# A change to a kernel

A Trainium2 kernel in raw Bass. Each change is traced through the code before it is run; then its result is given, and at the end why.

## The inputs

From the reference program:

~~~python
D_MODEL = 1024
BATCH = 1
SEQ = 512
DEPTH = 1
CHUNK = 64
N_PREV_CHUNKS = 8
BAND_CHUNKS = N_PREV_CHUNKS + 1
N_HEADS = 16
HEAD_DIM = 64
D_ATTN = N_HEADS * HEAD_DIM
D_CONV = D_MODEL
CONV_WIDTH = 3
MAX_REL = 256
D_FF = 4 * D_MODEL
N_BRANCHES = 2
EPS = 1e-6
NEG_INF = -1e30
DEPTH_2 = 2
F32 = jnp.float32
N_MIXERS = 4
GRID_W = 64
MEM_LEN = 256
NORM_EPS = 1e-6
ATT_HEADS = 16
ATT_KV_HEADS = 4
ATT_HEAD_DIM = D_MODEL // ATT_HEADS
ATT_Q_W = ATT_HEADS * ATT_HEAD_DIM
ATT_KV_W = ATT_KV_HEADS * ATT_HEAD_DIM
ROPE_THETA = 10000.0
WINDOW = 128
ATT_BLOCK = 128
NA_ROWS_MAX = 8
NA_COLS = 16
NA_QCOLS = 16
NA_KCOLS = NA_QCOLS + NA_COLS
X_HEADS = 4
X_HEAD_DIM = 128
X_W = X_HEADS * X_HEAD_DIM
HG_KEY_DIM = 128
HG_HEADS = D_MODEL // HG_KEY_DIM
HG_VAL_DIM = D_MODEL // HG_HEADS
HG_W = HG_HEADS * HG_KEY_DIM
HG_CHUNK = 16
SSM_INNER = 2 * D_MODEL
SSM_HEAD_DIM = 64
SSM_HEADS = SSM_INNER // SSM_HEAD_DIM
SSM_GROUPS = 8
SSM_HEADS_PER_GROUP = SSM_HEADS // SSM_GROUPS
def setup_inputs(seed=0):
    out = dict(first_inputs(seed))
    for name, value in second_inputs(seed + 1).items():
        if name != "x":
            out[name + "_2"] = value
    return out
def setup_inputs(seed=0):
    import zlib
    import numpy as np
    out = dict(_drawn_inputs(seed))
    spreads = {}
    factors = {'q_norm_g': 8.0,
     'k_norm_g': 8.0,
     'conv_b': 4.901,
     'b_gate': 8.0,
     'mem_norm_g_2': 4.602,
     'a_sink_2': 8.0,
     'b_lb_logits_2': 60.632,
     'ffn_conv_b_2': 4.283,
     'b_norm_g_2': 8.0}
    for name, (base, spread) in spreads.items():
        noise = np.random.default_rng([zlib.crc32(name.encode()), seed]).standard_normal(out[name].shape)
        drawn = base * np.exp(spread * noise) if base else spread * noise
        out[name] = jnp.asarray(drawn.astype(out[name].dtype))
    for name, factor in factors.items():
        out[name] = (out[name] * factor).astype(out[name].dtype)
    return out
~~~

## The kernel

This version passes the check below. Parts that the changes do not touch are left out, as marked.

~~~python
import itertools
from contextlib import ExitStack
import numpy as np
import concourse.bass as bass
from concourse import mybir
F32 = mybir.dt.float32
F32R = mybir.dt.float32r
ALU = mybir.AluOpType
ACT = mybir.ActivationFunctionType
P = 128
T = 512
D = 1024
DT = D // P
BLOCKS = T // P
# ... lines 15 to 17 left out
RING = 6
SLOT_TILES = 8
BANKS = 4
# ... lines 21 to 23 left out
TURN = 4
P_BUFS = 2 * TURN
EXT_W = 640
MEM = 256
KV_HEADS = 4
X_HEADS = 4
FF2 = 2816 // P
HG_HEADS, HG_CHUNK = 8, 16
CHUNKS = T // HG_CHUNK
BLOCK_CHUNKS = P // HG_CHUNK
TOKENS = ["q0", "q1", "k0", "k1", "v0", "v1"]
PLACED = {"conv": [0, 1] * 12, "a_in": [1, 2, 3, 0, 6, 1, 2, 3, 0, 1, 2, 3, 0, 1, 0, 1],
          "memk0": [0, 1, 0, 1], "memv0": [0, 1], "memk1": [0, 1, 0, 1], "memv1": [0, 1], "last1": [4, 5, 6, 7]}
WIDE = {"up0": (6,), "ffn_in0": (4, 5, 6), "ffn_in1": (4, 5, 6), "a_out": (4,), "b_in": (6, 5), "b_out": (4,)}
# ... lines 38 to 72 left out
        self.name, self.cbs, self.kt = name, cbs, kt
        self.first_slot, self.first_cb, self.prev = first_slot, first_cb, prev
        self.slots = cbs * kt // SLOT_TILES
        self.lead = name in LEAD
        self.free = None
    def made(self, c):
        if self.lead and c < BANKS:
            return self.first_slot + BANKS * self.kt // SLOT_TILES
        if self.kt % SLOT_TILES == 0:
            return c * (self.kt // SLOT_TILES) + self.first_slot + self.kt // SLOT_TILES
        return self.first_slot + ((c + 1) * self.kt - 1) // SLOT_TILES + 1
def place_accumulators(stages, names):
    last, turn = {}, 0
    for name in names:
        st = stages[name]
        st.banks, st.before = [], []
# ... lines 89 to 103 left out
        self.eng, self.own, self.count, self.last = eng, own, {}, None
    def wait(self):
        if self.last is not None:
            self.eng.wait_ge(*self.last)
    def __call__(self, ins, sem=None):
        sem = self.own if sem is None else sem
        ins.then_inc(sem, 1)
        self.count[sem] = self.count.get(sem, 0) + 1
        self.last = (sem, self.count[sem])
        return self.last
def f32(ap):
    return ap.bitcast(F32)
class Joined:
    def __init__(self, first, tiles, second):
        self.first, self.tiles, self.second = first, tiles, second
    def __getitem__(self, index):
        _, k, cols = index
        return self.first[:, k, cols] if k < self.tiles else self.second[:, k - self.tiles, cols]
class Unit:
    def __init__(self, q, k, width, bias, scale, sink, v, out_part, out_cols, last, dst, bank, blocks, at=0, heads_bias=None):
        self.q, self.k, self.width, self.bias, self.scale, self.sink = q, k, width, bias, scale, sink
        self.first = 3 * P - width if sink else 0
        self.v, self.out_part, self.out_cols, self.last, self.dst = v, out_part, out_cols, last, dst
        self.heads_bias, self.bank, self.at, self.blocks = heads_bias, bank, at, blocks
def build(nc, stream, x_in, mem_in, consts_in, rope_in, params_in, masks_in, ext_in, out):
    stages = {}
    slot = cb = 0
    prev = None
    for name, cbs, kt in STAGES:
# ... lines 133 to 138 left out
    with ExitStack() as ctx:
        def sem(name):
            return ctx.enter_context(nc.semaphore(name))
        KB = 1024
# ... lines 143 to 146 left out
        w_lo = sb("w_lo", [RING, SLOT_TILES, P], 0, F32R)
        w_hi = sb("w_hi", [RING, SLOT_TILES, P], 24 * KB, F32R)
        x_res = sb("x_res", [DT, T], 48 * KB)
        h_hi = sb("h_hi", [DT, T], 64 * KB, F32R)
        h_lo = sb("h_lo", [DT, T], 80 * KB, F32R)
        consts = sb("consts", [CONST_W], 96 * KB)
        at = 96 * KB + -(-4 * CONST_W // 32) * 32
# ... lines 154 to 157 left out
        small = {}
# ... lines 159 to 167 left out
        at = (at + 511) // 512 * 512
        ROPE_AT = at
        rope = sb("rope", [2, T], at)
        ffn_tmp = sb("ffn_tmp", [2, T], at)
        at += 4 * KB
        rstd_in = sb("rstd_in", [T], at)
# ... lines 174 to 178 left out
        square = ar("square", [2, T], 70)
        x_squares = ar("x_squares", [DT, T], 0)
        rms = ar("rms", [T], 74)
        rstd = ar("rstd", [T], 56)
# ... lines 183 to 207 left out
        o_lo2 = ar("o_lo2", [12, T], 0, F32R)
        o_hi2 = ar("o_hi2", [12, T], 24, F32R)
        o_hi3 = Joined(ar("o_hi_x", [X_HEADS - 1, T], 84, F32R), X_HEADS - 1,
                       Joined(ar("o_hi_x3", [1, T], 24, F32R), 1, sb("o_hi_heads", [HG_HEADS, T], 80 * KB, F32R)))
# ... lines 212 to 219 left out
        y_all = sb("y_all", [DT, T], 64 * KB)
        hid_hi = ar("hid_hi", [FF2, T], 0, F32R)
        hid_lo = ar("hid_lo", [FF2, T], 44, F32R)
# ... lines 223 to 238 left out
        def const(name, n=P):
            c = CONST_COLS[name]
            return consts[:, c:c + n]
        def param(name, i=0):
            c = PARAM_COLS[name]
            return params[:, c + i:c + i + 1]
        acc = [ctx.enter_context(nc.psum_tensor(f"acc{i}", [P, T], F32)) for i in range(BANKS)]
        ps_s = [ctx.enter_context(nc.psum_tensor(f"ps_s{i}", [P, T], F32)) for i in range(2)]
        ps_t = ctx.enter_context(nc.psum_tensor("ps_t", [P, T], F32))
        ps_o = ctx.enter_context(nc.psum_tensor("ps_o", [P, T], F32))
# ... lines 249 to 261 left out
        split_made = sem("split_made")
        slot_done = sem("slot_done")
        for s in stages.values():
            s.free = sem(f"free_{s.name}")
        place_accumulators(stages, [name for name, _, _ in STAGES if name not in TOKENS])
        banks = [*acc, *ps_s, ps_o, ps_t]
        SCORE_BANKS = [4, 5, 2, 3]
# ... lines 269 to 272 left out
        h_ready = sem("h_ready")
        x_hi_made = sem("x_hi_made")
# ... lines 275 to 285 left out
        hid_ready = sem("hid_ready")
        x_ready = sem("x_ready")
# ... lines 288 to 294 left out
        u_hi_made = sem("u_hi_made")
        hid_made = sem("hid_made")
        hid_hi_made = sem("hid_hi_made")
# ... lines 298 to 303 stand in the diff
        vt_done = sem("vt_done")
        v_ready = sem("v_ready")
        rope_half = sem("rope_half")
        s_ready = sem("s_ready")
        s_used = sem("s_used")
# ... lines 309 to 313 left out
        o_taken = sem("o_taken")
# ... lines 315 to 372 left out
        for layer in range(2):
# ... lines 374 to 394 left out
        after = lambda turn_: turn_ + (turn_ % TURN != TURN - 1)
# ... lines 396 to 399 left out
        HEAD_TILES = [0, 8, 18, 26, 36, 40]
# ... lines 401 to 403 left out
        def token_free(i):
            before = [j for j in range(i) if TOKEN_BANKS[j] == TOKEN_BANKS[i]]
            return (stages[TOKENS[before[-1] // BLOCKS]].free, before[-1] % BLOCKS + 1) if before else None
        def token_made(i):
            g, b = divmod(i, BLOCKS)
# ... lines 409 to 414 stand in the diff
        ACT_SLOTS = range(stages["b_in"].first_slot + 11, stages["b_out"].first_slot + 7)
        block = ctx.enter_context(nc.Block())
        @block.sync
        def _(sp):
            sp.dma_start(w_raw[:, 0, :], stream[0]).then_inc(loaded[0], 16)
            for i, part in enumerate(map(slice, X_CUTS[:-1], X_CUTS[1:])):
                sp.dma_start(x_res[:, part, :], x_in[:, part, :]).then_inc(x_loaded[i], 16)
# ... lines 422 to 431 left out
            for b in range(BLOCKS):
                for first in (0, DT // 2):
                    cols, tiles = slice(b * P, (b + 1) * P), slice(first, first + DT // 2)
# ... lines 435 to 461 left out
            for name, tiles in {"ffn_in0": 4 * DT, "b_in": 5 * DT, "ffn_in1": 6 * DT}.items():
# ... lines 463 to 468 left out
        def _(pe):
            n = {"sq": 0, "y": 0, "rms": 0, "v": 0, "unit": 0, "o": 0, "copied": 0, "h": 0, "x": 0}
            t_free = []
            def out_free():
                if n["copied"]:
                    pe.wait_ge(o_copied, n["copied"])
                if n["o"]:
                    pe.wait_ge(o_taken, n["o"])
# ... lines 477 to 480 left out
            def three_passes(st, ps, s, t, x_hi, x_lo, k, cols, done=1):
                hi, lo = w_hi[:, s, t, :], w_lo[:, s, t, :]
                nc.tensor.matmul(ps, hi, x_hi[:, k, 0:cols], start=(k == 0), stop=False)
                nc.tensor.matmul(ps, hi, x_lo[:, k, 0:cols], start=False, stop=False)
# ... lines 485 to 490 stand in the diff
                    pe.wait_ge(before.free, i + 1)
                elif st.name == "conv":
                    pe.wait_ge(stages["v1"].free, c + 3)
                elif st.name == "gate":
                    pe.wait_ge(s_used, n["unit"])
                elif c == BANKS and st.name not in ("a_out", "b_out"):
                    pe.wait_ge(s_used, n["unit"])
                    out_free()
            def products(st, c, x_hi, x_lo, ready=None):
                bank_free(st, c)
                for k in range(st.kt):
                    tile = c * st.kt + k
                    if tile % SLOT_TILES == 0:
                        pe.wait_ge(split_made, st.first_slot + tile // SLOT_TILES + 1)
                    if ready is not None:
                        ready(k)
                    three_passes(st, banks[st.banks[c]][:], (st.first_slot + tile // SLOT_TILES) % RING,
                                 tile % SLOT_TILES, x_hi, x_lo, k, T)
            def lead_step(st, k, x_hi, x_lo, cols=T, done=1):
                for c in range(BANKS):
                    tile = k * BANKS + c
                    if k == 0:
                        bank_free(st, c)
                    if tile % SLOT_TILES == 0:
# ... lines 515 to 539 stand in the diff
                for tile in range(first, end):
                    c, k = divmod(tile, st.kt)
                    if k == 0:
# ... lines 543 to 552 stand in the diff
                else:
                    for j in range(body):
                        products(st, j, x_hi, x_lo, ready if j == 0 else None)
                for c in range(body, st.cbs):
                    block_at(st, c, x_hi, x_lo)
            def waits_for(sem_, first):
                return lambda k: pe.wait_ge(sem_, first + k + 1)
# ... lines 560 to 564 left out
                nc.tensor.matmul(ps_t[:, 0:cols], ones, sq[:, n["sq"] % sq.shape[1], 0:cols],
                                 start=(i == 0), stop=(i == tiles - 1)).then_inc(sq_used, 1)
# ... lines 567 to 575 left out
                nc.tensor.matmul(ps_t[:, 0:cols], const("ones"), rstd_in[:, 0:cols], start=True, stop=True).then_inc(x_summed, 1)
# ... lines 577 to 584 left out
                    mm = nc.tensor.transpose(ps_t[:, b * P:(b + 1) * P], src[:, b * P:(b + 1) * P], const("ident"))
# ... lines 586 to 604 left out
                            mm = nc.tensor.transpose(ps_t[:, cols], src[:, b * P:(b + 1) * P], const("ident"))
# ... lines 606 to 612 left out
                        mm = nc.tensor.transpose(ps_t[:, b * P:(b + 1) * P], src[:, b * P:(b + 1) * P], const("ident"))
# ... lines 614 to 692 left out
                        mm = nc.tensor.transpose(ps_t[:, b * P:(b + 1) * P], rms[:, b * P:(b + 1) * P], const("ident"))
                    mm.then_inc(rms_turned, 1)
            def turn_tokens(g, at):
                if at in (2, 4, 6, 8):
# ... lines 697 to 700 left out
                    for c in range(BANKS):
                        cols = slice(c * P, (c + 1) * P)
                        mm = nc.tensor.transpose(ps_t[:, cols], qk_tok[:, i % 2, cols], const("ident"))
# ... lines 704 to 719 left out
            for c in range(st.cbs):
                if c % 2 == 0:
                    products(st, c, o_hi1, o_lo1, ready=waits_for(o_ready, 0) if c == 0 else None)
                else:
                    products(st, c, y_hi, y_lo, ready=waits_for(y_ready, 0) if c == 1 else None)
            looped(stages["out"], 4, h_hi, h_lo, ready=waits_for(m_ready, 0))
            for half in range(2):
# ... lines 727 to 763 stand in the diff
                for b in blocks:
                    cols = slice(b * P, (b + 1) * P)
                    if s == 0 and st.name == "last0":
                        bank_free(st, b)
                    for half in range(2):
                        k = 2 * s + half
                        if b == 0 and st.name == "last0":
                            pe.wait_ge(hid_ready, FF2 + k + 1)
# ... lines 772 to 775 left out
                        mm = nc.tensor.matmul(out_, hid_hi[:, k, cols], lo, start=False, stop=(k == st.kt - 1))
# ... lines 777 to 780 left out
            def last_turn(b):
                for half in range(2):
                    bank = banks[stages["last0"].banks[2 * (b % 2) + half]]
# ... lines 784 to 788 left out
                    for i in range(DT // 2):
                        mm = nc.tensor.transpose(bank[:, i * P:(i + 1) * P], last_o[:, b % 2, half, i * P:(i + 1) * P], const("ident"))
                    mm.then_inc(last_turned, 1)
            def last_blocks():
# ... lines 793 to 799 left out
                        last_slot(st, s, [b])
                    if b:
                        last_turn(b - 1)
# ... lines 803 to 809 stand in the diff
                block_tiles(st, (BANKS + 1) * DT + DT // 2, (BANKS + 2) * DT, h_hi, h_lo)
                for c in range(BANKS + 2, st.cbs):
                    block_at(st, c, h_hi, h_lo)
                n["h"] += DT
                if layer:
# ... lines 815 to 830 stand in the diff
                if k == 6:
                    n["rms"] += 1
                    n["x"] += 1
                    take_t(rms_ready, n["rms"])
                    pe.wait_ge(x_total, n["x"])
                    nc.tensor.matmul(ps_t[:, 0:MEM], const("ones"), mem_sq[:, 0, 0:MEM], start=True, stop=True)
                    for b in range(MEM // P):
                        mm = nc.tensor.matmul(ps_t[:, MEM + b:MEM + b + 1], mem_sq[:, 0, b * P:(b + 1) * P], const("ones")[:, 0:1],
                                              start=True, stop=True)
                    mm.then_inc(x_summed, 1)
# ... lines 841 to 882 left out
            def out_lead(k):
                pe.wait_ge(o_ready, DT + k + 1)
                if k == 0:
                    pe.wait_ge(s_used, len(units1) + X_FIRST)
# ... lines 887 to 892 left out
            pe.wait_ge(s_used, n["unit"])
            lead_tiles = BANKS * st.kt
            block_tiles(st, lead_tiles, lead_tiles + 4, o_hi2, o_lo2)
# ... lines 896 to 905 stand in the diff
                    first = (X_HEADS + 5 * h) * DT
                    at, end = first + HEAD_TILES[j], first + HEAD_TILES[j + 1]
                    if j == 2 and h > 1:
                        block_tiles(st, at, at + 4, h_hi, h_lo)
# ... lines 910 to 965 left out
                    mm = nc.tensor.transpose(ps_t[:, b * P:(b + 1) * P], hg_block_k[d][:, b * P:(b + 1) * P], const("ident"))
# ... lines 967 to 980 left out
                nc.tensor.matmul(ps_t[:], const("ones"), ffn_tmp[:, 0, :], start=True, stop=True).then_inc(sq_used, 1)
# ... lines 982 to 1026 left out
            head_out(HG_HEADS - 1)
            block_tiles(st, lead_tiles, lead_tiles + 3, o_hi3, o_lo2)
            head_sum(HG_HEADS - 1)
# ... lines 1030 to 1036 stand in the diff
            n = {"sq": 0, "y": 0, "rms": 0, "unit": 0, "rstd": 0, "x": 0, "next": 0}
            def squared(src, cols=T, sq=square):
                bufs = sq.shape[1]
                if n["sq"] >= bufs:
                    act.wait_ge(sq_used, n["sq"] - bufs + 1)
                nc.scalar.activation(sq[:, n["sq"] % bufs, 0:cols], src, ACT.Square).then_inc(sq_ready, 1)
                n["sq"] += 1
            def post_norm(st, sq=square):
                for i in range(DT):
                    if i < 3:
                        act.wait_ge(sq_used, n["sq"])
                    else:
# ... lines 1049 to 1062 stand in the diff
                    act.wait_ge(rms_used, n["rms"])
                nc.scalar.activation(dst[:, 0:cols], ps_t[:, 0:cols], ACT.Sqrt, scale=scale, bias=eps).then_inc(rms_ready, 1)
                n["rms"] += 1
            def x_half(i, gain, dst=None):
                nc.scalar.activation(h_hi[:, i, :] if dst is None else dst, x_res[:, i, :], ACT.Copy, scale=gain(i)).then_inc(x_hi_made, 1)
            def x_square(i, dst=None):
                if dst is None:
                    if i >= 2:
                        act.wait_ge(x_sq_used, (DT - 1) * (n["x"] // DT - 1) + i - 1)
                    dst = square[:, i % 2, :]
                nc.scalar.activation(dst, x_res[:, i, :], ACT.Square).then_inc(x_sq, 1)
                n["x"] += 1
            def x_root():
                root(n["x"] // DT, 1.0 / D, small["eps_d"][:], summed=x_summed)
# ... lines 1077 to 1092 left out
                def take(i):
                    u, b = units[i], (u0 + i) % TURN
                    act.wait_ge(pt_made, u0 + i + 1)
                    if u0 + i >= TURN:
                        act.wait_ge(pv_done, u0 + i // TURN * TURN)
                    nc.scalar.activation(p_t[:, b, turned(i):turned(i) + u.width], ps_t[:, 0:u.width], ACT.Copy).then_inc(pt_ready, 1)
# ... lines 1099 to 1195 left out
            for i in range(2 * HALF):
# ... lines 1197 to 1199 left out
                if i == HALF:
                    act.wait_ge(slot_done, stages["down0"].made(DT - 1))
                act.wait_ge(u_squared, i + 1)
                nc.scalar.activation(u_hi[:, i % HALF, :], t_, ACT.Copy).then_inc(u_hi_made, 1)
# ... lines 1204 to 1206 left out
            def gelus(layer):
                for i in range(FF2):
                    act.wait_ge(conv_ready, layer * FF2 + i + 1)
                    t_ = ffn_tmp[:, i % 2, :]
# ... lines 1211 to 1230 stand in the diff
                x_square(i)
            act.wait_ge(mem_loaded, 16)
            for i in range(DT // 2):
                nc.scalar.activation(mem_sq[:, i, :], mem[:, 2 * i:2 * i + 2, :].rearrange("p a n -> p (a n)"), ACT.Square).then_inc(x_sq, 2)
# ... lines 1235 to 1238 left out
            for i in range(10):
# ... lines 1240 to 1243 left out
                for a in range(0, P, quarter):
                    b = a + quarter if a % HEAD_DIM == 0 else a - quarter
                    nc.scalar.activation(ps_s[i % 2][a:a + quarter, :], banks[st.banks[i]][b:b + quarter, :], ACT.Copy,
                                         scale=-size if b > a else size).then_inc(rope_half, 1)
            def mem_halves(tiles):
                for i in tiles:
                    nc.scalar.activation(mem_hi[:, i, :], mem[:, i, :], ACT.Copy, scale=param("mem_g", i)).then_inc(x_hi_made, 1)
            def take_memory(layer):
                st_ = stages[f"memv{layer}"]
                act.wait_ge(slot_done, st_.first_slot + st_.slots)
                for b in range(MEM // P):
                    nc.scalar.activation(mem_v[layer][:, b, :], banks[st_.banks[b]][:], ACT.Copy,
                                         scale=small["rstd_mem"][:, MEM + b:MEM + b + 1]).then_inc(st_.free, 1)
            also = {2 * i: lambda i=i: mem_halves([i]) for i in range(DT)}
            for layer in range(2):
# ... lines 1259 to 1268 stand in the diff
                if 0 <= h < HG_HEADS:
                    act.wait_ge(st.free, X_HEADS + 5 * h + j + 1)
                    t_ = hg_in[h % 2][:, j, :]
                    nc.scalar.activation(t_, t_, func).then_inc(done, 1)
# ... lines 1273 to 1278 left out
            def head_logs(h):
                for d in range(2):
# ... lines 1281 to 1283 left out
                    nc.scalar.activation(f_, f_, ACT.Ln, scale=small["one_less"][:, i:i + 1],
                                         bias=small["lower"][:, i:i + 1]).then_inc(hg_ln, 1)
# ... lines 1286 to 1369 left out
                    head_forget(h + 1)
            head_keys(HG_HEADS - 1, 1)
# ... lines 1372 to 1378 stand in the diff
                if BLOCKS * half + b >= 2:
                    act.wait_ge(last_sum, BLOCKS * half + b - 1)
                nc.scalar.activation(ffn_tmp[:, b % 2, :], bank, ACT.Square, accum_out=last_sums[:, BLOCKS * half + b:BLOCKS * half + b + 1]).then_inc(last_sum, 1)
            for b in range(BLOCKS):
                if b < BLOCKS - 1:
                    act.wait_ge(last_made, b + 1)
                else:
                    act.wait_ge(slot_done, stages["last0"].first_slot + stages["last0"].slots)
# ... lines 1387 to 1390 left out
            for b in range(BLOCKS):
# ... lines 1392 to 1394 left out
                nc.scalar.activation(last_rms[:, b:b + 1], last_sums[:, BLOCKS + b:BLOCKS + b + 1], ACT.Sqrt, scale=1.0 / D,
                                     bias=last_rms[:, BLOCKS + b:BLOCKS + b + 1]).then_inc(last_root, 1)
# ... lines 1397 to 1401 left out
        def _(dve):
# ... lines 1403 to 1422 left out
            def x_rest(i, gain, dst=None, part=None):
                n["x_hi"] += 1
                dve.wait_ge(x_hi_made, n["x_hi"])
                step.wait()
                step(nc.vector.scalar_tensor_tensor(h_lo[:, i, :] if dst is None else dst, x_res[:, i, :], gain(i),
                                                    f32(h_hi[:, i, :] if part is None else part), ALU.mult, ALU.subtract), h_ready)
            def x_sum(i):
# ... lines 1430 to 1432 left out
                done = x_sq_used if i < DT - 1 else x_total
# ... lines 1434 to 1437 left out
            def x_sums():
                for i in range(1, DT):
                    dve.wait_ge(x_sq, n["x"] + i + 1)
                    step.wait()
# ... lines 1442 to 1484 stand in the diff
                step.wait()
                src, by = banks[st.banks[c]][:, 0:cols], rstd_of[:, 0:cols]
                if factor is None:
# ... lines 1488 to 1717 left out
            def conv_mlp(layer, next_gain, summed=True):
# ... lines 1719 to 1737 left out
                def hidden_rest(i):
                    dve.wait_ge(hid_hi_made, layer * FF2 + i + 1)
# ... lines 1740 to 1743 left out
                    if i:
                        hidden_rest(i - 1)
                    hidden(i)
# ... lines 1747 to 1753 stand in the diff
                    if i % (DT // 2) == 0:
                        dve.wait_ge(last_turned, 2 * b + i // (DT // 2) + 1)
                    bank, at = banks[stages["last0"].banks[2 * (b % 2) + i // (DT // 2)]], i % (DT // 2) * P
                    step.wait()
                    step(nc.vector.scalar_tensor_tensor(x_res[:, i, cols], bank[:, at:at + P], param("norm_g", 56 + i), x_res[:, i, cols],
                                                        ALU.mult, ALU.add), last_x)
            def last_blocks():
# ... lines 1761 to 1763 left out
                for b in range(BLOCKS):
# ... lines 1765 to 1770 left out
                    step(nc.vector.tensor_scalar(last_o[:, b % 2, 1, :], banks[stages["last1"].banks[b]][:], last_inv[:, b:b + 1], None, ALU.mult),
                         last_scaled[1])
                    if b:
# ... lines 1774 to 1781 stand in the diff
                split(o2[:, i, :], o_hi[:, i, 0:T], o_lo2[:, i, :], o_ready)
            for i in range(1, DT // 2):
                dve.wait_ge(x_sq, n["x"] + 2 * i + 2)
# ... lines 1785 to 2030 left out
    half = HEAD_DIM // 2
# ... lines 2032 to 2060 left out
    cols = np.concatenate([np.arange(h * HEAD_DIM, (h + 1) * HEAD_DIM) for h in perm])
    a_in, a_out, b_out = a["a_w_in_2"][0], a["a_w_out_2"][0], a["b_w_out_2"][0]
    a_in = np.concatenate([a_in[:, cols], a_in[:, D:]], 1)
    a_out = np.concatenate([a_out[cols], a_out[D:]], 0)
    b_in = weight_tiles(a["b_w_in_2"][0]).reshape(-1, DT, P, P)
    b_in = [b_in[40 + i] for i in range(X_HEADS)] + [b_in[8 * part + h] for h in range(HG_HEADS) for part in range(5)]
# ... lines 2067 to 2073 left out
    tiles = np.concatenate([np.asarray(o).reshape(-1, P, P) for o in order])
    at = 0
    for name, cbs, kt in STAGES:
# ... lines 2077 to 2102 left out
~~~

## The check

Each version is built for the chip and then run in the instruction-level simulator with its race detector on. The run must end, and the outputs must be finite and agree with the reference within bounds. A version can fail by a data race, a semaphore race, a deadlock, NaN or inf, wrong values, a read of memory that it has not written, or a refusal by the build. The simulator fills memory that was never written with NaN and refuses most reads of bytes that still belong to an earlier tile.

## Change 1, to the kernel above

~~~diff
--- before.py
+++ after.py
@@ -298,6 +298,16 @@
         y_sq = sem("y_sq")
         y_sq_used = sem("y_sq_used")
         y_sum = sem("y_sum")
+        y6_made = sem("y6_made")
+        ya_made = sem("ya_made")
+        ya_sq = sem("ya_sq")
+        ya_sum = sem("ya_sum")
+        ra_ready = sem("ra_ready")
+        ra_used = sem("ra_used")
+        ya_rstd = sem("ya_rstd")
+        xa_ready = sem("xa_ready")
+        xa_made = sem("xa_made")
+        ha_ready = sem("ha_ready")
         y_rstd = sem("y_rstd")
         rms_ready = sem("rms_ready")
         rms_used = sem("rms_used")
@@ -409,6 +419,8 @@
             st = stages[TOKENS[g]]
             return (tok_made, (BLOCKS - 1) * g + b + 1) if b < BLOCKS - 1 else (slot_done, st.first_slot + st.slots)
         LAST_SLOTS = 4
+        HALVES = (slice(0, T // 2), slice(T // 2, T))
+        SPLIT = 3
         last_y = y_all[:, 0:BLOCKS, :]
         last_o = y_all[:, BLOCKS:2 * BLOCKS, :].rearrange("p (b h) n -> p b h n", b=2)
         last_sums, last_rms, last_inv = small["head_sums"], small["head_root"], small["head_inv"]
@@ -485,6 +497,7 @@
                 mm = nc.tensor.matmul(ps, lo, x_hi[:, k, 0:cols], start=False, stop=(k == st.kt - 1))
                 if t == SLOT_TILES - 1 and done:
                     mm.then_inc(slot_done, done)
+                return mm
             def bank_free(st, c):
                 if st.before[c] is not None:
                     before, i = st.before[c]
@@ -515,25 +528,40 @@
                         pe.wait_ge(split_made, st.first_slot + tile // SLOT_TILES + 1)
                     three_passes(st, banks[st.banks[c]][:, 0:cols], (st.first_slot + tile // SLOT_TILES) % RING,
                                  tile % SLOT_TILES, x_hi, x_lo, k, cols, done)
-            def lead_first(st, x_hi, x_lo, halves, ready):
-                pe.wait_ge(split_made, st.first_slot + 1)
-                pe.wait_ge(x_hi_made, DT * halves + 1)
-                s = st.first_slot % RING
+            def half_lead(st, k, half, border, first):
+                cols = HALVES[half]
+                made, ready, at = (x_hi_made, h_ready, first) if half else (xa_made, ha_ready, SPLIT * border)
+                if k % 2 == 0:
+                    pe.wait_ge(split_made, st.first_slot + k // 2 + 1)
+                pe.wait_ge(made, at + k + 1)
+                s, t = (st.first_slot + k // 2) % RING, BANKS * (k % 2)
                 for c in range(BANKS):
-                    bank_free(st, c)
-                    ps = banks[st.banks[c]][:]
-                    nc.tensor.matmul(ps, w_hi[:, s, c, :], x_hi[:, 0, :], start=True, stop=False)
-                    nc.tensor.matmul(ps, w_lo[:, s, c, :], x_hi[:, 0, :], start=False, stop=False)
-                ready(0)
+                    if k == 0 and half == 0:
+                        bank_free(st, c)
+                    ps = banks[st.banks[c]][:, cols]
+                    nc.tensor.matmul(ps, w_hi[:, s, t + c, :], h_hi[:, k, cols], start=(k == 0 and half == 0), stop=False)
+                    nc.tensor.matmul(ps, w_lo[:, s, t + c, :], h_hi[:, k, cols], start=False, stop=False)
+                pe.wait_ge(ready, at + k + 1)
                 for c in range(BANKS):
-                    nc.tensor.matmul(banks[st.banks[c]][:], w_hi[:, s, c, :], x_lo[:, 0, :], start=False, stop=False)
-            def lead(st, x_hi, x_lo, ready, then=None, halves=None):
+                    mm = nc.tensor.matmul(banks[st.banks[c]][:, cols], w_hi[:, s, t + c, :], h_lo[:, k, cols], start=False, stop=False)
+                if half and k % 2:
+                    mm.then_inc(slot_done, 1)
+            def border_lead(st, border):
+                first = n["h"]
+                half_lead(st, 0, 0, border, first)
+                border_sums()
+                half_lead(st, 1, 0, border, first)
+                border_rstd()
+                half_lead(st, 2, 0, border, first)
+                for k in range(SPLIT):
+                    half_lead(st, k, 1, border, first)
+                for k in range(SPLIT, st.kt):
+                    pe.wait_ge(h_ready, first + k + 1)
+                    lead_step(st, k, h_hi, h_lo)
+            def lead(st, x_hi, x_lo, ready, then=None):
                 for k in range(st.kt):
-                    if k == 0 and halves is not None:
-                        lead_first(st, x_hi, x_lo, halves, ready)
-                    else:
-                        ready(k)
-                        lead_step(st, k, x_hi, x_lo)
+                    ready(k)
+                    lead_step(st, k, x_hi, x_lo)
                     if then is not None:
                         then(k)
             def block_tiles(st, first, end, x_hi, x_lo, cols=T, done=1):
@@ -543,10 +571,11 @@
                         bank_free(st, c)
                     if tile % SLOT_TILES == 0:
                         pe.wait_ge(split_made, st.first_slot + tile // SLOT_TILES + 1)
-                    three_passes(st, banks[st.banks[c]][:, 0:cols], (st.first_slot + tile // SLOT_TILES) % RING,
-                                 tile % SLOT_TILES, x_hi, x_lo, k, cols, done)
+                    mm = three_passes(st, banks[st.banks[c]][:, 0:cols], (st.first_slot + tile // SLOT_TILES) % RING,
+                                      tile % SLOT_TILES, x_hi, x_lo, k, cols, done)
+                return mm
             def block_at(st, c, x_hi, x_lo):
-                block_tiles(st, c * st.kt, (c + 1) * st.kt, x_hi, x_lo)
+                return block_tiles(st, c * st.kt, (c + 1) * st.kt, x_hi, x_lo)
             def looped(st, body, x_hi, x_lo, ready=None, then=None):
                 if st.lead:
                     lead(st, x_hi, x_lo, ready, then)
@@ -727,37 +756,64 @@
                 looped(stages[f"up{half}"], 4, up_hi, up_lo, ready=waits_for(h_ready, n["h"]), then=early_norm)
                 looped(stages[f"down{half}"], 4, u_hi, u_lo, ready=waits_for(u_ready, half * HALF))
             n["h"] += DT
-            def square_sums(src, last):
-                for b in range(BLOCKS):
+            def half_sums(src, half, last):
+                for b in (2 * half, 2 * half + 1):
                     mm = nc.tensor.matmul(ps_t[:, b:b + 1], src[:, b * P:(b + 1) * P], const("ones")[:, 0:1],
-                                          start=False, stop=last and b == BLOCKS - 1)
+                                          start=False, stop=last and b % 2 == 1)
                 return mm
-            def turning(st, count):
-                bank_free(st, 0)
-                for _ in range(count):
-                    nc.tensor.matmul(banks[st.banks[0]][:, 0:P], const("ones"), const("ident"), start=True, stop=True)
-            def last_block(st, x_hi, x_lo, sq, then):
-                tiles = st.cbs * st.kt
-                block_tiles(st, tiles - st.kt, tiles - 3, x_hi, x_lo)
+            def half_zero(half):
+                nc.tensor.matmul(ps_t[:, 2 * half:2 * half + 2], const("ones"), small["zero"][:].to_broadcast([P, 2]), start=True, stop=False)
+            def half_rstd(half, bank):
+                for b in (2 * half, 2 * half + 1):
+                    mm = nc.tensor.matmul(bank[:, b * P:(b + 1) * P], rstd[:, b:b + 1].to_broadcast([P, P]), const("ident"), start=True, stop=True)
+                return mm
+            def half_tiles(st, first, end, half, x_hi, x_lo):
+                cols = HALVES[half]
+                bank = ps_s[1] if half else banks[st.banks[DT - 1]]
+                for k in range(first, end):
+                    tile = (DT - 1) * st.kt + k
+                    if k == 0 and half == 0:
+                        bank_free(st, DT - 1)
+                    if k == 0 or tile % SLOT_TILES == 0:
+                        pe.wait_ge(split_made, st.first_slot + tile // SLOT_TILES + 1)
+                    at, t = (st.first_slot + tile // SLOT_TILES) % RING, tile % SLOT_TILES
+                    nc.tensor.matmul(bank[:, cols], w_hi[:, at, t, :], x_hi[:, k, cols], start=(k == 0), stop=False)
+                    nc.tensor.matmul(bank[:, cols], w_hi[:, at, t, :], x_lo[:, k, cols], start=False, stop=False)
+                    mm = nc.tensor.matmul(bank[:, cols], w_lo[:, at, t, :], x_hi[:, k, cols], start=False, stop=(k == st.kt - 1))
+                    if half and t == SLOT_TILES - 1:
+                        mm.then_inc(slot_done, 1)
+                return mm
+            def last_block(st, x_hi, x_lo, sq):
+                tiles = st.kt
+                half_tiles(st, 0, tiles - 3, 0, x_hi, x_lo)
                 n["rms"] += 1
                 n["y"] += 1
+                border.update(st=st, sq=sq[:, (DT - 1) % 2, :])
                 take_t(rms_ready, n["rms"])
                 pe.wait_ge(y_sq_used, (DT - 2) * n["y"])
-                nc.tensor.matmul(ps_t[:, 0:BLOCKS], const("ones"), small["zero"][:].to_broadcast([P, BLOCKS]), start=True, stop=False)
-                square_sums(rstd_in, False)
-                block_tiles(st, tiles - 3, tiles, x_hi, x_lo)
-                turning(then, 4)
+                half_zero(0)
+                half_sums(rstd_in, 0, False)
+                half_tiles(st, tiles - 3, tiles, 0, x_hi, x_lo).then_inc(ya_made, 1)
+                pe.wait_ge(s_used, n["unit"])
+                out_free()
+                half_tiles(st, 0, 3, 1, x_hi, x_lo)
+                pe.wait_ge(ya_sq, n["y"])
+                half_sums(border["sq"], 0, True).then_inc(ya_sum, 1)
+                half_tiles(st, 3, 6, 1, x_hi, x_lo)
+                pe.wait_ge(ra_used, n["y"])
+                half_rstd(0, ps_o).then_inc(ya_rstd, 1)
+                half_tiles(st, 6, tiles, 1, x_hi, x_lo)
+            def border_sums():
+                half_zero(1)
+                half_sums(rstd_in, 1, False)
                 pe.wait_ge(y_sq, DT * n["y"])
-                square_sums(sq[:, (DT - 1) % 2, :], True).then_inc(y_sum, 1)
-                turning(then, 2)
-                out_free()
+                half_sums(border["sq"], 1, True).then_inc(y_sum, 1)
+            def border_rstd():
+                pe.wait_ge(border["st"].free, DT)
                 pe.wait_ge(rms_used, n["rms"])
-                for b in range(BLOCKS):
-                    mm = nc.tensor.matmul(ps_o[:, b * P:(b + 1) * P], rstd[:, b:b + 1].to_broadcast([P, P]), const("ident"),
-                                          start=True, stop=True)
-                mm.then_inc(y_rstd, 1)
-                turning(then, 9)
+                half_rstd(1, ps_s[1]).then_inc(y_rstd, 1)
                 n["o"] += 1
+            border = {}
             def last_slot(st, s, blocks):
                 slot = st.first_slot + s
                 pe.wait_ge(split_made, slot + 1)
@@ -803,7 +859,7 @@
                 last_turn(BLOCKS - 1)
             def conv_mlp(layer):
                 st = stages[f"ffn_in{layer}"]
-                lead(st, h_hi, h_lo, waits_for(h_ready, n["h"]), halves=4 + 2 * layer)
+                border_lead(st, 2 * layer)
                 block_at(st, BANKS, h_hi, h_lo)
                 block_tiles(st, (BANKS + 1) * DT, (BANKS + 1) * DT + DT // 2, h_hi, h_lo)
                 summed_norm()
@@ -815,16 +871,16 @@
                     last_blocks()
                     return
                 st = stages["ffn_out0"]
-                for c in range(st.cbs - 1):
-                    if c == 0:
-                        products(st, 0, hid_hi, hid_lo, ready=waits_for(hid_ready, 0))
-                    else:
-                        block_at(st, c, hid_hi, hid_lo)
-                last_block(st, hid_hi, hid_lo, ffn_tmp, stages["b_in"])
-            def mixer_out(st, x_hi, then, first=BANKS):
-                for c in range(first, st.cbs - 1):
+                products(st, 0, hid_hi, hid_lo, ready=waits_for(hid_ready, 0))
+                for c in range(1, DT - 2):
+                    block_at(st, c, hid_hi, hid_lo)
+                block_at(st, DT - 2, hid_hi, hid_lo).then_inc(y6_made, 1)
+                last_block(st, hid_hi, hid_lo, ffn_tmp)
+            def mixer_out(st, x_hi, first=BANKS):
+                for c in range(first, DT - 2):
                     block_at(st, c, x_hi, o_lo2)
-                last_block(st, x_hi, o_lo2, square, then)
+                block_at(st, DT - 2, x_hi, o_lo2).then_inc(y6_made, 1)
+                last_block(st, x_hi, o_lo2, square)
             st = stages["a_in"]
             def both_norms(k):
                 early_norm(k)
@@ -896,10 +952,10 @@
             for k in range(len(A_OUT_TURNS), st.kt):
                 out_lead(k)
             block_tiles(st, lead_tiles + 4, lead_tiles + st.kt, o_hi2, o_lo2)
-            mixer_out(st, o_hi2, stages["ffn_in0"], BANKS + 1)
+            mixer_out(st, o_hi2, BANKS + 1)
             conv_mlp(0)
             st = stages["b_in"]
-            lead(st, h_hi, h_lo, waits_for(h_ready, n["h"]), halves=5)
+            border_lead(st, 1)
             n["h"] += DT
             def head_in(h, j):
                 if h < HG_HEADS:
@@ -1030,7 +1086,7 @@
             block_tiles(st, lead_tiles + 3, lead_tiles + early, o_hi3, o_lo2, done=0)
             out_lead(11, done=1 + early // SLOT_TILES)
             block_tiles(st, lead_tiles + early, lead_tiles + st.kt, o_hi3, o_lo2)
-            mixer_out(st, o_hi3, stages["ffn_in1"], BANKS + 1)
+            mixer_out(st, o_hi3, BANKS + 1)
             conv_mlp(1)
         @block.scalar
         def _(act):
@@ -1049,14 +1105,15 @@
                         act.wait_ge(y_sq_used, (DT - 2) * n["y"] + i - 2)
                     if i < DT - 1:
                         act.wait_ge(st.free, i + 1)
-                        src = y_all[:, i, :]
-                    else:
-                        nc.scalar.activation(small["root_warm"][:], small["eps_d"][:], ACT.Sqrt)
-                        act.wait_ge(slot_done, st.made(i))
-                        src = banks[st.banks[i]][:]
-                    nc.scalar.activation(sq[:, i % 2, :] if i else ps_t[:], src, ACT.Square).then_inc(y_sq, 1)
+                        nc.scalar.activation(sq[:, i % 2, :] if i else ps_t[:], y_all[:, i, :], ACT.Square).then_inc(y_sq, 1)
                 n["y"] += 1
-                root(n["y"], 1.0 / D, small["eps_d"][:], BLOCKS, summed=y_sum)
+                nc.scalar.activation(small["root_warm"][:], small["eps_d"][:], ACT.Sqrt)
+                act.wait_ge(ya_made, n["y"])
+                nc.scalar.activation(sq[:, (DT - 1) % 2, HALVES[0]], banks[st.banks[DT - 1]][:, HALVES[0]], ACT.Square).then_inc(ya_sq, 1)
+                act.wait_ge(ya_sum, n["y"])
+                if n["rms"]:
+                    act.wait_ge(rms_used, n["rms"])
+                nc.scalar.activation(rms[:, 0:2], ps_t[:, 0:2], ACT.Sqrt, scale=1.0 / D, bias=small["eps_d"][:]).then_inc(ra_ready, 1)
             def root(sums, scale, eps, cols=T, dst=rms, summed=sq_used):
                 act.wait_ge(summed, sums)
                 if n["rms"]:
@@ -1211,20 +1268,28 @@
                     nc.scalar.activation(t_, t_, ACT.Gelu_apprx_tanh).then_inc(gelu_ready, 1)
                     act.wait_ge(hid_made, layer * FF2 + i + 1)
                     nc.scalar.activation(hid_hi[:, i, :], t_, ACT.Copy).then_inc(hid_hi_made, 1)
-            def next_input(gain, summed=True):
+            def next_input(st, gain, sq=square):
                 first = DT * n["next"]
+                def first_half(i):
+                    act.wait_ge(xa_ready, SPLIT * (n["y"] - 1) + i + 1)
+                    nc.scalar.activation(h_hi[:, i, HALVES[0]], x_res[:, i, HALVES[0]], ACT.Copy, scale=gain(i)).then_inc(xa_made, 1)
                 n["next"] += 1
+                first_half(0)
+                first_half(1)
+                act.wait_ge(slot_done, st.made(DT - 1))
+                nc.scalar.activation(sq[:, (DT - 1) % 2, HALVES[1]], ps_s[1][:, HALVES[1]], ACT.Square).then_inc(y_sq, 1)
+                first_half(2)
+                act.wait_ge(y_sum, n["y"])
+                nc.scalar.activation(rms[:, 2:4], ps_t[:, 2:4], ACT.Sqrt, scale=1.0 / D, bias=small["eps_d"][:]).then_inc(rms_ready, 1)
+                n["rms"] += 1
                 for i in range(DT):
                     act.wait_ge(x_ready, first + i + 1)
-                    x_half(i, gain)
-                    if summed:
-                        x_square(i, x_squares[:, i, :] if i else ps_t[:])
+                    if i < SPLIT:
+                        nc.scalar.activation(h_hi[:, i, HALVES[1]], x_res[:, i, HALVES[1]], ACT.Copy, scale=gain(i)).then_inc(x_hi_made, 1)
                     else:
-                        squared(x_res[:, i, :])
-                if summed:
-                    x_root()
-                else:
-                    root(n["sq"], 1.0 / D, small["eps_d"][:])
+                        x_half(i, gain)
+                    x_square(i, x_squares[:, i, :] if i else ps_t[:])
+                x_root()
             for i in range(DT):
                 act.wait_ge(stages["down1"].free, i + 1)
                 x_half(i, lambda i: param("norm_g", i))
@@ -1259,10 +1324,10 @@
                 also[after(side_done(f"memv{layer}", 0))] = lambda layer=layer: take_memory(layer)
             attention(units_win + units_x[0], probs2, probs2_t, also)
             post_norm(stages["a_out"])
-            next_input(lambda i: param("norm_g", 16 + i))
+            next_input(stages["a_out"], lambda i: param("norm_g", 16 + i))
             gelus(0)
             post_norm(stages["ffn_out0"], sq=ffn_tmp)
-            next_input(lambda i: param("norm_g", 32 + i))
+            next_input(stages["ffn_out0"], lambda i: param("norm_g", 32 + i), ffn_tmp)
             st = stages["b_in"]
             v0 = 2
             def head_act(h, j, func, done):
@@ -1372,7 +1437,7 @@
             head_square(HG_HEADS - 1)
             head_root()
             post_norm(stages["b_out"])
-            next_input(lambda i: param("norm_g", 48 + i))
+            next_input(stages["b_out"], lambda i: param("norm_g", 48 + i))
             gelus(1)
             def last_square(half, b):
                 bank = banks[stages[f"last{half}"].banks[b]][:]
@@ -1442,43 +1507,80 @@
                     step(nc.vector.tensor_tensor(ps_t[:] if i < DT - 1 else rstd_in[:], ps_t[:], x_squares[:, i, :], ALU.add),
                          x_total if i == DT - 1 else None)
                 n["x"] += DT
-            def add_norm(gain, next_gain=None, summed=True):
+            def add_norm(st, gain, next_gain):
                 n["y"] += 1
                 n["rms"] += 1
+                spread = (ps_o, ps_s[1])
+                def scaled_y(i, half):
+                    cols = HALVES[half]
+                    step.wait()
+                    step(nc.vector.scalar_tensor_tensor(ps_s[0][:, cols], y_all[:, i, cols], gain(i), spread[half][:, cols], ALU.mult, ALU.mult),
+                         o_taken if i == DT - 1 and half else None)
+                def add(i, half):
+                    step.wait()
+                    cols = HALVES[half] if i < SPLIT else slice(0, T)
+                    step(nc.vector.tensor_tensor(x_res[:, i, cols], ps_s[0][:, cols], x_res[:, i, cols], ALU.add), x_ready if half else xa_ready)
+                def rest(i, half):
+                    if i >= SPLIT:
+                        x_rest(i, next_gain)
+                        return
+                    cols = HALVES[half]
+                    if half:
+                        n["x_hi"] += 1
+                        dve.wait_ge(x_hi_made, n["x_hi"])
+                    else:
+                        dve.wait_ge(xa_made, SPLIT * (n["y"] - 1) + i + 1)
+                    step.wait()
+                    step(nc.vector.scalar_tensor_tensor(h_lo[:, i, cols], x_res[:, i, cols], next_gain(i), f32(h_hi[:, i, cols]),
+                                                        ALU.mult, ALU.subtract), h_ready if half else ha_ready)
+                def inverse(half, used):
+                    at = slice(2 * half, 2 * half + 2)
+                    step.wait()
+                    step(nc.vector.reciprocal(rstd[:, at], rms[:, at]), used)
+                dve.wait_ge(ra_ready, n["y"])
+                inverse(0, ra_used)
+                dve.wait_ge(ya_rstd, n["y"])
+                scaled_y(0, 0)
+                for i in range(SPLIT):
+                    add(i, 0)
+                    if i + 1 < SPLIT:
+                        scaled_y(i + 1, 0)
+                        rest(i, 0)
+                dve.wait_ge(y_sq, DT * n["y"])
+                step.wait()
+                step(nc.vector.tensor_copy(y_all[:, DT - 1, HALVES[1]], ps_s[1][:, HALVES[1]]), st.free)
+                rest(SPLIT - 1, 0)
                 dve.wait_ge(rms_ready, n["rms"])
-                step.wait()
-                step(nc.vector.reciprocal(rstd[:, 0:BLOCKS], rms[:, 0:BLOCKS]), rms_used)
+                inverse(1, rms_used)
                 dve.wait_ge(y_rstd, n["y"])
-                def scaled_y(i):
-                    step.wait()
-                    step(nc.vector.scalar_tensor_tensor(ps_s[i % 2][:], y_all[:, i, :], gain(i), ps_o[:], ALU.mult, ALU.mult),
-                         o_taken if i == DT - 1 else None)
-                def rest(i):
-                    if next_gain is not None:
-                        x_rest(i, next_gain)
-                scaled_y(0)
-                for i, after in zip(range(DT), [*range(1, DT), None]):
-                    step.wait()
-                    step(nc.vector.tensor_tensor(x_res[:, i, :], ps_s[i % 2][:], x_res[:, i, :], ALU.add), x_ready)
-                    if after is not None:
-                        scaled_y(after)
-                    rest(i)
-                if next_gain is not None and summed:
-                    x_sums()
+                scaled_y(0, 1)
+                for i in range(DT):
+                    add(i, 1)
+                    if i + 1 < DT:
+                        if i + 1 >= SPLIT:
+                            scaled_y(i + 1, 0)
+                        scaled_y(i + 1, 1)
+                    rest(i, 1)
+                x_sums()
             def take(st, c, dst):
                 dve.wait_ge(slot_done, st.made(c))
                 step.wait()
                 step(nc.vector.tensor_copy(dst, banks[st.banks[c]][:]), st.free)
             def take_y(st, sq):
                 for i in range(DT):
-                    if i < DT - 1:
+                    if i < DT - 2:
                         take(st, i, y_all[:, i, :])
+                    elif i == DT - 2:
+                        dve.wait_ge(y6_made, n["y"] + 1)
+                        step.wait()
+                        step(nc.vector.tensor_copy(y_all[:, i, :], banks[st.banks[i]][:]), st.free)
                     if i >= 2:
                         dve.wait_ge(y_sq, DT * n["y"] + i)
                         step.wait()
                         step(nc.vector.tensor_tensor(ps_t[:] if i < DT - 1 else rstd_in[:], ps_t[:], sq[:, (i - 1) % 2, :], ALU.add), y_sq_used)
-                dve.wait_ge(y_sq, DT * (n["y"] + 1))
-                take(st, DT - 1, y_all[:, DT - 1, :])
+                dve.wait_ge(ya_sq, n["y"] + 1)
+                step.wait()
+                step(nc.vector.tensor_copy(y_all[:, DT - 1, HALVES[0]], banks[st.banks[DT - 1]][:, HALVES[0]]))
             def scaled(st, c, dst, factor=None, rstd_of=rstd_in):
                 cols = dst.shape[-1]
                 dve.wait_ge(slot_done, st.made(c))
@@ -1747,7 +1849,7 @@
                 hidden_rest(FF2 - 1)
                 if layer == 0:
                     take_y(stages["ffn_out0"], ffn_tmp)
-                    add_norm(lambda i: param("norm_g", 24 + i), next_gain, summed)
+                    add_norm(stages["ffn_out0"], lambda i: param("norm_g", 24 + i), next_gain)
             def last_add(b):
                 cols = slice(b * P, (b + 1) * P)
                 for i in range(DT):
@@ -1774,8 +1876,9 @@
                         last_add(b - 1)
                 last_add(BLOCKS - 1)
             def mixer_out(layer):
-                take_y(stages["ab"[layer] + "_out"], square)
-                add_norm(lambda i: param("norm_g", 32 * layer + 8 + i), lambda i: param("norm_g", 32 * layer + 16 + i))
+                st = stages["ab"[layer] + "_out"]
+                take_y(st, square)
+                add_norm(st, lambda i: param("norm_g", 32 * layer + 8 + i), lambda i: param("norm_g", 32 * layer + 16 + i))
             def split_out(i, o_hi, taken=None):
                 if taken is not None:
                     dve.wait_ge(o_copied, taken)
~~~

### Trace

1. The hunks in order.
   - Ten semaphores are added.
   - `HALVES` and `SPLIT = 3` are added.
   - `three_passes`, `block_tiles` and `block_at` now return the last matmul.
   - `lead_first` becomes `half_lead` and `border_lead` (stage banks 0..3, `h_hi`, `h_lo`, `slot_done`).
   - `square_sums`, `turning` and the old `last_block` become `half_zero`, `half_sums`, `half_rstd`, `half_tiles`, `border_sums` and `border_rstd` (`ps_t`, `ps_o`, `ps_s[1]`, `rstd`).
   - PE callers are adapted, and column block 6 increments `y6_made`.
   - ACT `post_norm` and `next_input` are split in halves.
   - DVE `add_norm` and `take_y` are split in halves. `ps_s[0]` is the only scratch, and `ps_s[1]` carries y and then rstd for half 1.

2. Do slot counts still hold when half 0 of block 7 increments nothing? For kt=12, `made(6)` = 83//8+1 = 11, so it needs tile 87, which is in block 7. DVE no longer waits for it: `dve.wait_ge(y6_made, n["y"] + 1)`. `made(5)` = 9 needs tile 71, the end of block 5. For kt=22, `made(5)` = 131//8+1 = 17 needs tile 135 in block 6, and block 6 does not wait for take 5 (four rotating accumulators give a wait on an earlier block). Half 1 increments at tiles 87 and 95, or at 159, 167 and 175. The totals are 12 and 22 as before. At most three slots are held, and RING is 6.

3. Does any matmul get two increments? `y6_made` rides on tile 83 (83%8=3) or 153 (153%8=1), where `three_passes` adds none. `ya_made` rides on half 0, where `if half and` is false. Both are single.

4. Lead slots: `half_lead` uses slot k//2 and t = 4*(k%2)+c. Half 1 at k=1 increments the first slot. Slot 1 is left to `lead_step(3)`, whose tile is 15, with t = 7. `split_made` for slot 1 was waited at k=2, half 0. The count closes at four slots.

5. Accumulation bits: half 0 at k=0 starts with `start=(k == 0 and half == 0)`. The Trainium skill's PSUM page says this clears the whole bank's bits and sets only the columns written. Half 1's first matmul on columns 256..511 therefore overwrites, and its next adds. `lead_step(3)` adds over 512 columns. No second start hits these banks. The two halves of block 7 lie in different banks. In `ps_t`, `half_zero(1)` clears bits only after sum 0 is complete, and columns 0:2 are not accumulated again.

6. Is `ps_t` 0:2 read while PE writes it again? ACT's half-0 Sqrt precedes `first_half(0)` on ACT's FIFO queue, through `ra_ready`, DVE and `xa_ready`. `border_sums` follows `half_lead(0,0)`, which waited on `xa_made`. ACT reads 2:4 after `y_sum`, then writes `ps_t` with `x_square(0)`. This is ordered.

7. `ps_s[1]`: PE writes half 1 after `s_used` and `out_free`. In `ffn_out0` the earlier accumulator there belongs to `ffn_in0`, and its readers precede `hid_ready`. In `a_out` and `b_out` the wide bank is 4, not 5. ACT squares it after `slot_done`. DVE copies it after `y_sq` reaches DT*n, then increments `free` to 8. `border_rstd` waits `free` 8 before overwriting it with rstd. DVE reads that after `y_rstd`. The head code's last use of bank 5 is left out, though b_out consumes the head outputs first.

8. `ps_o` and `ps_s[0]`: `half_rstd(0, ps_o)` follows `out_free`. DVE reads after `ya_rstd`, and PE writes `ps_o` no more in the border. `o_taken` fires at `scaled_y(7,1)`, before `add(7,1)` reads `ps_s[0]`. Could `ffn_in`'s block 4 write `ps_s[0]` then? It follows `lead_step(7)`, which waits `h_ready` first+8. That is incremented after `add(7,1)`, so it closes. The lead banks cannot be 4, 5 or 6, as far as the old code shows: it wrote them while DVE used both `ps_s` and `ps_o`. The placement lines themselves are left out.

9. Aliases. `y_all` and `h_hi` both start at 64 KB. `first_half(i)` writes columns 0:256 of tile i after `add(i,0)`, so after `scaled_y(i,0)` read them. The second half waits `x_ready`, after `scaled_y(i,1)`. For i>=3 both halves were read first. `y_all[:, 7, 256:]` is written before `h_hi` tile 7.

10. `hid_lo` covers arena 44..88 KB, so `rstd` (56) starts tile 6 and `rms` (74) starts tile 15. Now `rms[:, 0:2]` is written while half 1 of block 7 may still read `hid_lo`. Is that a race? The write touches columns 0:2 of tile 15. Half 1 reads columns 256:512, and half 0 completed before `ya_made`. `rstd[:, 0:2]` is the same case in tile 6. `rms[:, 2:4]` comes after `slot_done`. The bytes are disjoint.

11. `o_hi_heads` lies at 80 KB, over `h_lo`. DVE's `rest(0,0)` writes `h_lo[:, 0, 0:256]` while half 1 of b_out may still run; it reads head 0 at columns 256:512. These are disjoint again, and half 0's reads ended before `ya_made`. Half-1 writes and all of i>=3 follow `y_sq` = 8n, which follows `slot_done`. `x_squares` at 0 is also written after that.

12. Square buffer: ACT at i=7 still runs the loop's `y_sq_used` wait for 6(n-1)+5. That fifth increment is DVE's i=6, which read `sq[1]` from i=5. Writing `sq[1]` is safe. `rstd_in` stays until `x_sums`, after `y_sum` through `rms_ready`.

13. Counts per border:
    - `xa_ready`, `xa_made` and `ha_ready` are 3 each, with bases 0, 3 and 6 for borders 0, 1 and 2.
    - `y_sq` is 7+1 and `st.free` is 6+1+1.
    - `x_ready`, `x_hi_made` (3+5) and `h_ready` (3+5) are 8 each.
    - `rms_ready` and `rms_used` are one each, with the later `x_root` unchanged.

14. `half_lead` half 1 waits `x_hi_made` at `first + k + 1` with first = `n["h"]`, where the old code used 8*(4, 5, 6). Do they agree? `x_hi_made` before ffn_in0 is 32, by the old constant. `n["h"]` is 32 if the memory's low parts also increment `h_ready`. `x_rest` pairs one `x_hi_made` with one `h_ready`, but the memory code and some increments of `n["h"]` are left out. Each later border adds 8 to both. Nothing printed contradicts equality.

15. Deadlock: trace border 0.
    - PE finishes half 1 needing only `ya_sq` and `ra_used`. ACT gives `ya_sq` after `ya_made`, and DVE gives `ra_used` after `ra_ready`.
    - DVE runs `add(0..2, 0)`, needing `xa_made` 1 and 2. ACT gives both before its `slot_done` wait. Then `y_sq` 8 lets DVE free block 7.
    - `half_lead(0,0)` may need `free` 8, which nothing later on PE blocks. `border_sums` gives `y_sum`. ACT's third half precedes that wait, so DVE's `rest(2,0)` proceeds.
    - `inverse(1)` gives `rms_used`, then `border_rstd` gives `y_rstd`. No cycle is found.

16. Operands: `scaled_y` has one PSUM tensor input and `add` has one. All PSUM writes are fp32. `rms[:, 0:2]` is overwritten only after `rms_used` for the preceding root. Ten more semaphores are added, and the total is not printed.

17. Forecast: no fault is established. The riskiest new access is the early write of `rms`, `rstd` and `h_lo` over operands of the still running half 1. It closes by disjoint columns, with `ya_made` on half 0's last matmul. The remaining doubt is the base `n["h"]` for `x_hi_made` and the unseen bank placement. The expected result is a pass.

Verdict before the run: it passes the check (chance of passing: 80 in 100).

### Result

The version passed the check. It also gave the right result on a Trainium2 chip.

## Why change 1 passed

A near version deadlocked:

~~~text
DeadlockException: Deadlock detected!
simulate(): machine quiescent with 39 timeline(s) still parked — deadlock:
  core 0 I-10672: parked on SemWait { wait: SyncWait { sync_type: semaphore, id: 182, ant_name: Some("y_sq_used"), wait_mode: sem_ge_imm, wait_value: Some(6), wait_reg: None }, receive_overhead_ns: 29 }
  core 0 I-17886: parked on SemWait { wait: SyncWait { sync_type: semaphore, id: 144, ant_name: Some("free_a_out"), wait_mode: sem_ge_imm, wait_value: Some(7), wait_reg: None }, receive_overhead_ns: 8 }
~~~

From that version to this one (the hunks that bear on the fault; one other is left out):

~~~diff
--- before.py
+++ after.py
@@ -299,4 +299,5 @@
         y_sq_used = sem("y_sq_used")
         y_sum = sem("y_sum")
+        y6_made = sem("y6_made")
         ya_made = sem("ya_made")
         ya_sq = sem("ya_sq")
@@ -497,4 +498,5 @@
                 if t == SLOT_TILES - 1 and done:
                     mm.then_inc(slot_done, done)
+                return mm
             def bank_free(st, c):
                 if st.before[c] is not None:
@@ -570,8 +572,9 @@
                     if tile % SLOT_TILES == 0:
                         pe.wait_ge(split_made, st.first_slot + tile // SLOT_TILES + 1)
-                    three_passes(st, banks[st.banks[c]][:, 0:cols], (st.first_slot + tile // SLOT_TILES) % RING,
-                                 tile % SLOT_TILES, x_hi, x_lo, k, cols, done)
+                    mm = three_passes(st, banks[st.banks[c]][:, 0:cols], (st.first_slot + tile // SLOT_TILES) % RING,
+                                      tile % SLOT_TILES, x_hi, x_lo, k, cols, done)
+                return mm
             def block_at(st, c, x_hi, x_lo):
-                block_tiles(st, c * st.kt, (c + 1) * st.kt, x_hi, x_lo)
+                return block_tiles(st, c * st.kt, (c + 1) * st.kt, x_hi, x_lo)
             def looped(st, body, x_hi, x_lo, ready=None, then=None):
                 if st.lead:
@@ -869,13 +872,13 @@
                     return
                 st = stages["ffn_out0"]
-                for c in range(st.cbs - 1):
-                    if c == 0:
-                        products(st, 0, hid_hi, hid_lo, ready=waits_for(hid_ready, 0))
-                    else:
-                        block_at(st, c, hid_hi, hid_lo)
+                products(st, 0, hid_hi, hid_lo, ready=waits_for(hid_ready, 0))
+                for c in range(1, DT - 2):
+                    block_at(st, c, hid_hi, hid_lo)
+                block_at(st, DT - 2, hid_hi, hid_lo).then_inc(y6_made, 1)
                 last_block(st, hid_hi, hid_lo, ffn_tmp)
             def mixer_out(st, x_hi, first=BANKS):
-                for c in range(first, st.cbs - 1):
+                for c in range(first, DT - 2):
                     block_at(st, c, x_hi, o_lo2)
+                block_at(st, DT - 2, x_hi, o_lo2).then_inc(y6_made, 1)
                 last_block(st, x_hi, o_lo2, square)
             st = stages["a_in"]
@@ -1566,6 +1569,10 @@
             def take_y(st, sq):
                 for i in range(DT):
-                    if i < DT - 1:
+                    if i < DT - 2:
                         take(st, i, y_all[:, i, :])
+                    elif i == DT - 2:
+                        dve.wait_ge(y6_made, n["y"] + 1)
+                        step.wait()
+                        step(nc.vector.tensor_copy(y_all[:, i, :], banks[st.banks[i]][:]), st.free)
                     if i >= 2:
                         dve.wait_ge(y_sq, DT * n["y"] + i)
~~~

The easiest place to break was DVE's take of block 6. Near version: `if i < DT - 1` sent it through `take`, which waits `slot_done` at `st.made(c)`. For `a_out` (kt 12), `made(6)` = `first_slot` + 83//8 + 1 = `first_slot` + 11. That count needs tile 87, which is k = 3 of block 7. Half 0 never increments `slot_done` (`if half and t == SLOT_TILES - 1`), and half 1 is issued later on PE, behind `pe.wait_ge(y_sq_used, (DT - 2) * n["y"])`.

The message fits. I-10672 is parked on `y_sq_used` 6, likely that PE wait. I-17886 is parked on `free_a_out` 7, likely ACT's `act.wait_ge(st.free, i + 1)` at i = 6. DVE's sixth `y_sq_used` increment comes at i = 7, after its take of block 6, so the cycle closes.

The passing version puts `y6_made` on block 6's last matmul, tile 83, and waits `dve.wait_ge(y6_made, n["y"] + 1)`. The old kernel was protected because `block_tiles(st, tiles - st.kt, tiles - 3, x_hi, x_lo)` ran tile 87 with its increment before the `y_sq_used` wait.

The rule comes from the code: a wait must not need an increment issued behind a wait that depends on it.

The trace in hindsight. Step 2 decided it: it found that `made(6)` needs tile 87 and that DVE waits `y6_made` instead. Step 15 is false in "PE finishes half 1 needing only `ya_sq` and `ra_used`". `last_block` also waits in `take_t`, on `y_sq_used` 6 and `s_used`, and in `out_free` before half 1, and `half_tiles` waits `split_made` inside it. The `y_sq_used` wait is where the near version stopped. Step 17 ranks the early writes of `rms`, `rstd` and `h_lo` as riskiest. The recorded failure lies in the block 6 wait. Steps 7, 8, 14 and 16 rested partly on left-out lines: head code, bank placement, the base `n["h"]`, the semaphore total. The pass settles these for the checker, and the chip run gave the right result.

To carry over. When a block's matmuls are split in halves and only the later half increments a shared slot semaphore, recompute which tile each earlier block's rounded-up count needs. Check that this tile is issued before any wait that depends on that block being taken.
